# Overflow expert blocks: where the runtime loop of the MoE scales its result and adds it to the accumulator

A Trainium2 kernel in Tile, reviewed for correctness before it was run.

## The reference

~~~python
import math
import jax
import jax.numpy as jnp
from jax import lax
import numpy as np
D_MODEL = 1024
BATCH = 1
SEQ = 1024
DEPTH = 1
GRID_W = 64
CTX_LEN = 256
EPS = 1e-6
MIX_WIDTH = D_MODEL
SSD_INNER = MIX_WIDTH // 2
SSD_HEAD_DIM = 64
SSD_HEADS = SSD_INNER // SSD_HEAD_DIM
SSD_GROUPS = 2
SSD_HEADS_PER_GROUP = SSD_HEADS // SSD_GROUPS
SSD_STATE = 128
CONV_WIDTH = 5
CONV_DIM = SSD_INNER + 2 * SSD_GROUPS * SSD_STATE
CHUNK = 128
DT_MIN = 0.001
DT_MAX = 0.1
ATTN_WIDTH = MIX_WIDTH - SSD_INNER
HEAD_DIM = 64
ATTN_Q_HEADS = ATTN_WIDTH // HEAD_DIM
ATTN_KV_HEADS = 2
Q_PER_KV = ATTN_Q_HEADS // ATTN_KV_HEADS
KV_WIDTH = ATTN_KV_HEADS * HEAD_DIM
WINDOW = 128
BLOCK = 128
ROPE_BASE = 10000.0
IN_COLS = SSD_INNER + CONV_DIM + 2 * SSD_HEADS + ATTN_WIDTH + 2 * KV_WIDTH
N_GROUPS = 4
EXPERTS_PER_GROUP = 8
N_EXPERTS = N_GROUPS * EXPERTS_PER_GROUP
TOP_K = 2
EXPERT_DIM = D_MODEL // 2
MOE_BLOCK = 128
kernel_name = 'hymba_ssd_swa_hmoe_prefix_dit'
def rms_norm(x, gain):
    xf = x.astype(jnp.float32)
    y = xf * lax.rsqrt(jnp.mean(xf * xf, axis=-1, keepdims=True) + EPS)
    return (y * gain).astype(x.dtype)
def _flip(t):
    return jnp.flip(t, axis=1)
def split_projection(p):
    sizes = [SSD_INNER, CONV_DIM, 2 * SSD_HEADS, ATTN_WIDTH, KV_WIDTH, KV_WIDTH]
    return jnp.split(p, np.cumsum(sizes)[:-1].tolist(), axis=-1)
def centred_dwconv(u, w, b):
    out = lax.conv_general_dilated(
        u, w[:, None, :].astype(u.dtype), window_strides=(1,),
        padding=((CONV_WIDTH // 2, CONV_WIDTH // 2),),
        dimension_numbers=('NWC', 'WIO', 'NWC'), feature_group_count=u.shape[-1])
    return out + b.astype(u.dtype)
def ssd_inputs(xbc, dt_raw, conv_w, conv_b, dt_bias):
    b, L = xbc.shape[:2]
    u = jax.nn.silu(centred_dwconv(xbc, conv_w, conv_b))
    xs, bm, cm = jnp.split(u, [SSD_INNER, SSD_INNER + SSD_GROUPS * SSD_STATE], axis=-1)
    xs = xs.reshape(b, L, SSD_HEADS, SSD_HEAD_DIM)
    bm = bm.reshape(b, L, SSD_GROUPS, SSD_STATE)
    cm = cm.reshape(b, L, SSD_GROUPS, SSD_STATE)
    dt = jax.nn.softplus(dt_raw.astype(jnp.float32).reshape(b, L, 2, SSD_HEADS) + dt_bias)
    return xs, bm, cm, dt
def ssd_scan(xs, dt, a, bm, cm, h0, need_y=True):
    f32 = jnp.float32
    b, L = xs.shape[:2]
    nc = L // CHUNK
    G, R, P, N = SSD_GROUPS, SSD_HEADS_PER_GROUP, SSD_HEAD_DIM, SSD_STATE
    xg = xs.astype(f32).reshape(b, nc, CHUNK, G, R, P)
    dtc = dt.astype(f32).reshape(b, nc, CHUNK, G, R)
    bc = bm.astype(f32).reshape(b, nc, CHUNK, G, N)
    a_cs = jnp.cumsum(dtc * a.reshape(G, R), axis=2)
    a_last = a_cs[:, :, -1]
    dtx = dtc[..., None] * xg
    states = jnp.einsum('bcjgn,bcjgr,bcjgrp->bcgrpn', bc, jnp.exp(a_last[:, :, None] - a_cs), dtx)
    def step(h, inp):
        s, al = inp
        return jnp.exp(al)[..., None, None] * h + s, h
    h_final, h_prev = lax.scan(step, h0.astype(f32),
                               (jnp.moveaxis(states, 1, 0), jnp.moveaxis(a_last, 1, 0)))
    if not need_y:
        return None, h_final
    cc = cm.astype(f32).reshape(b, nc, CHUNK, G, N)
    tri = jnp.tril(jnp.ones((CHUNK, CHUNK), dtype=bool))
    seg = a_cs[:, :, :, None] - a_cs[:, :, None, :]
    decay = jnp.exp(jnp.where(tri[:, :, None, None], seg, -jnp.inf))
    cb = jnp.einsum('bcign,bcjgn->bcijg', cc, bc)
    y_diag = jnp.einsum('bcijgr,bcjgrp->bcigrp', cb[..., None] * decay, dtx)
    y_off = jnp.einsum('bcign,cbgrpn->bcigrp', cc, h_prev) * jnp.exp(a_cs)[..., None]
    return (y_diag + y_off).reshape(b, L, SSD_HEADS, P), h_final
def ssd_output(y, xs, z, d_skip, gain):
    b, L = xs.shape[:2]
    y = y + d_skip.astype(jnp.float32)[:, None] * xs.astype(jnp.float32)
    y = y.reshape(b, L, SSD_INNER) * jax.nn.silu(z.astype(jnp.float32))
    return rms_norm(y, gain).astype(z.dtype)
def axial_rope_tables(rows):
    row = jnp.repeat(jnp.arange(rows), GRID_W)
    col = jnp.tile(jnp.arange(GRID_W), rows)
    n_freq = HEAD_DIM // 4
    inv_freq = ROPE_BASE ** (-jnp.arange(n_freq, dtype=jnp.float32) / n_freq)
    ang = jnp.concatenate([row[:, None] * inv_freq, col[:, None] * inv_freq], axis=-1)
    ang = jnp.concatenate([ang, ang], axis=-1)
    return jnp.cos(ang), jnp.sin(ang)
def apply_rope(t, cos, sin):
    half = HEAD_DIM // 2
    rot = jnp.concatenate([-t[..., half:], t[..., :half]], axis=-1)
    return (t * cos[:, None] + rot * sin[:, None]).astype(t.dtype)
def softmax_with_sink(logits, sink):
    full = jnp.concatenate([logits, jnp.broadcast_to(sink, logits.shape[:-1] + (1,))], axis=-1)
    return jax.nn.softmax(full, axis=-1)[..., :-1]
def windowed_attention(q, k, v, k_ctx, v_ctx, sinks):
    f32 = jnp.float32
    b, L = q.shape[:2]
    nb = L // BLOCK
    scale = HEAD_DIM ** -0.5
    qb = q.reshape(b, nb, BLOCK, ATTN_KV_HEADS, Q_PER_KV, HEAD_DIM)
    def band(t):
        tp = jnp.pad(t, ((0, 0), (BLOCK, BLOCK), (0, 0), (0, 0)))
        tp = tp.reshape(b, nb + 2, BLOCK, ATTN_KV_HEADS, HEAD_DIM)
        return jnp.concatenate([tp[:, :-2], tp[:, 1:-1], tp[:, 2:]], axis=2)
    kw, vw = band(k), band(v)
    s_loc = jnp.einsum('bnqhgd,bnkhd->bnhgqk', qb, kw, preferred_element_type=f32) * scale
    blk = jnp.arange(nb)[:, None, None] * BLOCK
    q_pos = blk + jnp.arange(BLOCK)[None, :, None]
    k_pos = blk + jnp.arange(3 * BLOCK)[None, None, :] - BLOCK
    valid = (jnp.abs(k_pos - q_pos) <= WINDOW) & (k_pos >= 0) & (k_pos < L)
    s_loc = jnp.where(valid[None, :, None, None], s_loc, -jnp.inf)
    s_ctx = jnp.einsum('bnqhgd,bkhd->bnhgqk', qb, k_ctx, preferred_element_type=f32) * scale
    sink = sinks.astype(f32).reshape(ATTN_KV_HEADS, Q_PER_KV)[:, :, None, None]
    p = softmax_with_sink(jnp.concatenate([s_loc, s_ctx], axis=-1), sink)
    p_loc = p[..., :3 * BLOCK].astype(v.dtype)
    p_ctx = p[..., 3 * BLOCK:].astype(v.dtype)
    o = (jnp.einsum('bnhgqk,bnkhd->bnqhgd', p_loc, vw)
         + jnp.einsum('bnhgqk,bkhd->bnqhgd', p_ctx, v_ctx))
    return o.reshape(b, L, ATTN_WIDTH)
def context_attention(q_c, k_c, v_c, sinks):
    b, Lc = q_c.shape[:2]
    qg = q_c.reshape(b, Lc, ATTN_KV_HEADS, Q_PER_KV, HEAD_DIM)
    s = jnp.einsum('bqhgd,bkhd->bhgqk', qg, k_c, preferred_element_type=jnp.float32) * HEAD_DIM ** -0.5
    sink = sinks.astype(jnp.float32).reshape(ATTN_KV_HEADS, Q_PER_KV)[:, :, None, None]
    p = softmax_with_sink(s, sink).astype(v_c.dtype)
    return jnp.einsum('bhgqk,bkhd->bqhgd', p, v_c).reshape(b, Lc, ATTN_WIDTH)
def hier_moe(h, w_group, b_group, w_expert, b_expert, w_gate, w_up, w_down):
    f32 = jnp.float32
    n_tok, d = h.shape
    g_prob = jax.nn.softmax((h @ w_group).astype(f32) + b_group, axis=-1)
    g_w, g_idx = lax.top_k(g_prob, 1)
    e_logits = ((h @ w_expert).astype(f32) + b_expert).reshape(n_tok, N_GROUPS, EXPERTS_PER_GROUP)
    e_sel = e_logits[jnp.arange(n_tok), g_idx[:, 0]]
    e_w, e_idx = lax.top_k(jax.nn.softmax(e_sel, axis=-1), TOP_K)
    weights = g_w * e_w / jnp.sum(e_w, axis=-1, keepdims=True)
    expert = g_idx * EXPERTS_PER_GROUP + e_idx
    n_assign = n_tok * TOP_K
    flat_e = expert.reshape(n_assign).astype(jnp.int32)
    flat_tok = jnp.repeat(jnp.arange(n_tok, dtype=jnp.int32), TOP_K)
    flat_w = weights.reshape(n_assign)
    order = jnp.argsort(flat_e)
    sorted_e = flat_e[order]
    counts = jnp.zeros((N_EXPERTS,), jnp.int32).at[flat_e].add(1)
    start = jnp.cumsum(counts) - counts
    padded = (counts + MOE_BLOCK - 1) // MOE_BLOCK * MOE_BLOCK
    ends = jnp.cumsum(padded)
    pstart = ends - padded
    dest = pstart[sorted_e] + jnp.arange(n_assign, dtype=jnp.int32) - start[sorted_e]
    n_blocks = -(-n_assign // MOE_BLOCK) + N_EXPERTS
    n_slots = n_blocks * MOE_BLOCK
    tok_buf = jnp.full((n_slots,), n_tok, jnp.int32).at[dest].set(flat_tok[order])
    w_buf = jnp.zeros((n_slots,), f32).at[dest].set(flat_w[order])
    h_pad = jnp.concatenate([h, jnp.zeros((1, d), h.dtype)], axis=0)
    x_buf = h_pad[tok_buf].reshape(n_blocks, MOE_BLOCK, d)
    blk_e = jnp.searchsorted(ends, jnp.arange(n_blocks, dtype=jnp.int32) * MOE_BLOCK, side='right')
    blk_e = jnp.minimum(blk_e, N_EXPERTS - 1)
    def expert_block(args):
        xb, e = args
        return (jax.nn.silu(xb @ w_gate[e]) * (xb @ w_up[e])) @ w_down[e]
    y_buf = lax.map(expert_block, (x_buf, blk_e)).reshape(n_slots, d)
    out = jax.ops.segment_sum(y_buf.astype(f32) * w_buf[:, None], tok_buf, num_segments=n_tok + 1)
    return out[:n_tok].astype(h.dtype)
def setup_inputs(seed: int = 0) -> dict:
    key = jax.random.key(seed)
    ks = jax.random.split(key, 26)
    f32 = jnp.float32
    def nrm(k, shape, scale):
        return jax.random.normal(k, shape, f32) * scale
    u = jax.random.uniform(ks[10], (DEPTH, 2, SSD_HEADS), f32)
    dt0 = jnp.exp(u * (math.log(DT_MAX) - math.log(DT_MIN)) + math.log(DT_MIN))
    return {
        'x': nrm(ks[0], (BATCH, SEQ, D_MODEL), 1.0),
        'c': nrm(ks[1], (BATCH, D_MODEL), 1.0),
        'ctx': nrm(ks[2], (BATCH, CTX_LEN, D_MODEL), 1.0),
        'c_ctx': nrm(ks[3], (D_MODEL,), 1.0),
        'w_ada': nrm(ks[4], (DEPTH, D_MODEL, 6 * D_MODEL), 0.5 * D_MODEL ** -0.5),
        'b_ada': nrm(ks[5], (DEPTH, 6 * D_MODEL), 0.02),
        'norm1': 1.0 + nrm(ks[6], (DEPTH, D_MODEL), 0.02),
        'w_in': nrm(ks[7], (DEPTH, D_MODEL, IN_COLS), D_MODEL ** -0.5),
        'conv_w': nrm(ks[8], (DEPTH, CONV_WIDTH, CONV_DIM), CONV_WIDTH ** -0.5),
        'conv_b': nrm(ks[9], (DEPTH, CONV_DIM), 0.02),
        'dt_bias': dt0 + jnp.log(-jnp.expm1(-dt0)),
        'a_log': jnp.log(jax.random.uniform(ks[11], (DEPTH, 2, SSD_HEADS), f32, 1.0, 16.0)),
        'd_skip': 1.0 + nrm(ks[12], (DEPTH, SSD_HEADS), 0.1),
        'ssd_norm': 1.0 + nrm(ks[13], (DEPTH, SSD_INNER), 0.02),
        'attn_sinks': nrm(ks[14], (DEPTH, ATTN_Q_HEADS), 1.0),
        'w_out': nrm(ks[15], (DEPTH, MIX_WIDTH, D_MODEL), MIX_WIDTH ** -0.5),
        'norm2': 1.0 + nrm(ks[16], (DEPTH, D_MODEL), 0.02),
        'w_group': nrm(ks[17], (DEPTH, D_MODEL, N_GROUPS), D_MODEL ** -0.5),
        'b_group': nrm(ks[18], (DEPTH, N_GROUPS), 0.01),
        'w_expert': nrm(ks[19], (DEPTH, D_MODEL, N_EXPERTS), D_MODEL ** -0.5),
        'b_expert': nrm(ks[20], (DEPTH, N_EXPERTS), 0.01),
        'w_gate': nrm(ks[21], (DEPTH, N_EXPERTS, D_MODEL, EXPERT_DIM), D_MODEL ** -0.5),
        'w_up': nrm(ks[22], (DEPTH, N_EXPERTS, D_MODEL, EXPERT_DIM), D_MODEL ** -0.5),
        'w_down': nrm(ks[23], (DEPTH, N_EXPERTS, EXPERT_DIM, D_MODEL), EXPERT_DIM ** -0.5),
        'norm_final': 1.0 + nrm(ks[24], (D_MODEL,), 0.02),
    }
def reference(x, c, ctx, c_ctx, w_ada, b_ada, norm1, w_in, conv_w, conv_b, dt_bias, a_log,
              d_skip, ssd_norm, attn_sinks, w_out, norm2, w_group, b_group, w_expert, b_expert,
              w_gate, w_up, w_down, norm_final):
    b, n_tok, d = x.shape
    n_ctx = ctx.shape[1]
    rows = n_tok // GRID_W
    cos, sin = axial_rope_tables(rows)
    h0 = jnp.zeros((b, SSD_GROUPS, SSD_HEADS_PER_GROUP, SSD_HEAD_DIM, SSD_STATE), jnp.float32)
    for layer in range(DEPTH):
        last = layer == DEPTH - 1
        mod_x = jax.nn.silu(c) @ w_ada[layer] + b_ada[layer]
        mod_c = jax.nn.silu(c_ctx) @ w_ada[layer] + b_ada[layer]
        sh1, sc1, g1, sh2, sc2, g2 = jnp.split(mod_x[:, None, :], 6, axis=-1)
        csh1, csc1, cg1, csh2, csc2, cg2 = jnp.split(mod_c, 6, axis=-1)
        hx = rms_norm(x, norm1[layer]) * (1 + sc1) + sh1
        hc = rms_norm(ctx, norm1[layer]) * (1 + csc1) + csh1
        zx, xbc_x, dt_x, qx, kx, vx = split_projection(hx @ w_in[layer])
        zc, xbc_c, dt_c, qc, kc, vc = split_projection(hc @ w_in[layer])
        xs_x, bm_x, cm_x, dtv_x = ssd_inputs(xbc_x, dt_x, conv_w[layer], conv_b[layer], dt_bias[layer])
        xs_c, bm_c, cm_c, dtv_c = ssd_inputs(xbc_c, dt_c, conv_w[layer], conv_b[layer], dt_bias[layer])
        A = -jnp.exp(a_log[layer].astype(jnp.float32))
        y_cf, h_cf = ssd_scan(xs_c, dtv_c[:, :, 0], A[0], bm_c, cm_c, h0, need_y=not last)
        y_cb, h_cb = ssd_scan(_flip(xs_c), _flip(dtv_c[:, :, 1]), A[1], _flip(bm_c), _flip(cm_c), h0,
                              need_y=not last)
        y_xf, _ = ssd_scan(xs_x, dtv_x[:, :, 0], A[0], bm_x, cm_x, h_cf)
        y_xb, _ = ssd_scan(_flip(xs_x), _flip(dtv_x[:, :, 1]), A[1], _flip(bm_x), _flip(cm_x), h_cb)
        ssd_x = ssd_output(y_xf + _flip(y_xb), xs_x, zx, d_skip[layer], ssd_norm[layer])
        qx = apply_rope(qx.reshape(b, n_tok, ATTN_Q_HEADS, HEAD_DIM), cos, sin)
        kx = apply_rope(kx.reshape(b, n_tok, ATTN_KV_HEADS, HEAD_DIM), cos, sin)
        vx = vx.reshape(b, n_tok, ATTN_KV_HEADS, HEAD_DIM)
        kc = kc.reshape(b, n_ctx, ATTN_KV_HEADS, HEAD_DIM)
        vc = vc.reshape(b, n_ctx, ATTN_KV_HEADS, HEAD_DIM)
        attn_x = windowed_attention(qx, kx, vx, kc, vc, attn_sinks[layer])
        x = x + g1 * (jnp.concatenate([ssd_x, attn_x], axis=-1) @ w_out[layer])
        h2 = rms_norm(x, norm2[layer]) * (1 + sc2) + sh2
        moe_x = hier_moe(h2.reshape(b * n_tok, d), w_group[layer], b_group[layer], w_expert[layer],
                         b_expert[layer], w_gate[layer], w_up[layer], w_down[layer])
        x = x + g2 * moe_x.reshape(b, n_tok, d)
        if not last:
            ssd_c = ssd_output(y_cf + _flip(y_cb), xs_c, zc, d_skip[layer], ssd_norm[layer])
            attn_c = context_attention(qc.reshape(b, n_ctx, ATTN_Q_HEADS, HEAD_DIM), kc, vc, attn_sinks[layer])
            ctx = ctx + cg1 * (jnp.concatenate([ssd_c, attn_c], axis=-1) @ w_out[layer])
            h2c = rms_norm(ctx, norm2[layer]) * (1 + csc2) + csh2
            moe_c = hier_moe(h2c.reshape(b * n_ctx, d), w_group[layer], b_group[layer], w_expert[layer],
                             b_expert[layer], w_gate[layer], w_up[layer], w_down[layer])
            ctx = ctx + cg2 * moe_c.reshape(b, n_ctx, d)
    return rms_norm(x, norm_final)
_drawn_inputs = setup_inputs
def setup_inputs(seed=0):
    import zlib
    import numpy as np
    out = dict(_drawn_inputs(seed))
    spreads = {}
    factors = {'ctx': 3.006,
     'norm1': 6.17,
     'conv_b': 5.474,
     'd_skip': 48.432,
     'ssd_norm': 7.989,
     'attn_sinks': 8.0,
     'norm2': 4.794,
     'b_group': 8.0,
     'b_expert': 8.0,
     'norm_final': 8.043}
    for name, (base, spread) in spreads.items():
        noise = np.random.default_rng([zlib.crc32(name.encode()), seed]).standard_normal(out[name].shape)
        drawn = base * np.exp(spread * noise) if base else spread * noise
        out[name] = jnp.asarray(drawn.astype(out[name].dtype))
    for name, factor in factors.items():
        out[name] = (out[name] * factor).astype(out[name].dtype)
    return out
~~~

## The kernel before

This version read memory that it had not written, or went out of bounds:

~~~text
RuntimeError: Attempt to read data for psum tensor py_9668 (id: 449) accessed memory that's potentially conflicting with
  - py_9535 (line 96, id: 447)
~~~

Parts that the change does not touch are left out, as marked.

~~~python
from contextlib import ExitStack
import numpy as np
import concourse.bass as bass
import concourse.tile as tile
from concourse import mybir
from concourse._compat import with_exitstack
F32 = mybir.dt.float32
F32R = mybir.dt.float32r
BF = mybir.dt.bfloat16
I32 = mybir.dt.int32
AF = mybir.ActivationFunctionType
OP = mybir.AluOpType
AX = mybir.AxisListType
P = 128
D = 1024
NT = 1024
NCX = 256
NBX = NT // P
NBC = NCX // P
NB = NBX + NBC
KC = D // P
NE = 32
ED = 512
EPS = 1e-6
V_CT, V_N1, V_BADA, V_CW, V_CB, V_SN, V_AL, V_DTB, V_DSK, V_SNK, V_BR, V_WR = (
    0, 16, 24, 40, 80, 88, 92, 108, 124, 132, 140, 176)
NV = V_WR + KC * 36
C_ID, C_SEL, C_COS, C_SIN, C_U, C_L, C_US, C_LS, C_ONE, C_BL, C_BR, C_SELB, C_IO, C_TOK = (
    0, 128, 130, 386, 642, 770, 898, 1026, 1154, 1282, 1410, 1538, 1666, 1698)
C_FIRST = C_U
NC = 1706
OOB = 1 << 20
NR, NL = 12, 13
AHEAD, WAIT, ZS = 2, 2, (2, 100)
FIXED, MID, REST = 3, 12, 13
ON_POOL = (9, 11)
# ... lines 37 to 66 left out
class Pool:
    def __init__(self, tc, name, side="left"):
        self.p = tc.alloc_tile_pool(name=name, bufs=1, side=side, reuse_waits="tile")
    def __call__(self, shape, name, bufs=1, dt=F32, size=None, tag=None):
# ... lines 71 to 73 left out
        t = self.p.tile([P, size or n], dt, name=name, tag=tag or name, bufs=bufs)
# ... lines 75 to 77 left out
class Kern:
    def __init__(self, ctx, tc, a, out, dbg=None):
# ... lines 80 to 82 left out
        self.cst = ctx.enter_context(tc.tile_pool(name="cst", bufs=1))
        self.sml = ctx.enter_context(tc.tile_pool(name="sml", bufs=4))
        self.ps = ctx.enter_context(tc.tile_pool(name="ps", bufs=1, space=bass.MemoryType.PSUM))
        self.dram = ctx.enter_context(tc.tile_pool(name="dram", bufs=1, space=bass.MemoryType.DRAM))
    def pool(self, name, side="left"):
        return Pool(self.tc, name, side)
    def bank(self, shape, name="b", tag="A"):
# ... lines 90 to 93 left out
        return shaped(self.ps.tile([P, 512], F32, name=name, tag=tag, bufs=2)[:, :n], shape)
    def bank2(self, name="bb"):
        return self.ps.tile([P, 1024], F32, name=name, tag="W", bufs=2)
    def load(self, out, in_, after=None, eng=None):
        i = (eng or self.nc.sync).dma_start(out=out, in_=in_)
        if after is not None:
            self.tc.add_manual_dep(i.ins, after.ins.name, mybir.DependencyInfo(mybir.DependencyClass.Sync, mybir.DependencyReason.DATA), reason="order of loads")
# ... lines 101 to 107 left out
    def setup(self):
        nc, a = self.nc, self.a
        self.C = self.cst.tile([P, NC], F32, name="C")
        self.V = self.cst.tile([P, NV], F32, name="V")
# ... lines 112 to 114 left out
        self.eps = self.cst.tile([P, 1], F32, name="eps")
        nc.vector.memset(self.eps, EPS)
        self.spacer = self.cst.tile([1, 1], F32, name="spacer")
    def setup2(self):
        self.nc.scalar.dma_start(out=self.C[:, C_FIRST:], in_=self.a["consts"][:, C_FIRST:])
        d = lambda nm, sh: self.dram.tile(sh, F32, name=nm)
# ... lines 121 to 130 left out
    def ada_lhs(self):
        nc = self.nc
        self.sT = self.cst.tile([P, KC, 32], F32, name="sT")
# ... lines 134 to 157 left out
    def ada_first(self):
# ... lines 159 to 168 left out
        mod = self.cst.tile([P, 16, 2], F32, name="mod")
# ... lines 170 to 172 left out
        self.A1 = self.cst.tile([P, 8, 2], F32, name="A1")
# ... lines 174 to 197 left out
    def norm_x(self, b0, b1):
        nc = self.nc
        for b in range(b0, b1):
# ... lines 201 to 208 left out
            st = self.sml.tile([P, 2], F32, name="xss")
# ... lines 210 to 386 left out
    def rates(self):
# ... lines 388 to 422 left out
        self.csd = self.dram.tile([2, 64, P], F32, name="csd")
# ... lines 424 to 485 left out
    def ssd_a(self, c):
        nc, C = self.nc, self.C
        v, g_ = nc.vector, nc.gpsimd
        R = []
# ... lines 490 to 508 left out
        M = R[1]
# ... lines 510 to 553 left out
    def keys(self):
# ... lines 555 to 557 left out
        self.identb = self.cst.tile([P, P], BF, name="identb")
        self.band = self.cst.tile([P, 2, P], BF, name="band")
        nc.vector.tensor_copy(self.identb, self.ident)
        nc.vector.tensor_copy(self.band, C[:, C_BL:C_BL + 2 * P].rearrange("p (a b) -> p a b", a=2))
        self.nsk = self.cst.tile([P, 8], F32, name="nsk")
# ... lines 563 to 596 left out
    def scores(self, b, gp, qT):
# ... lines 598 to 602 left out
        st = self.sml.tile([P, 4, 4], F32, name="sst")
# ... lines 604 to 690 left out
    def out_a(self, b):
# ... lines 692 to 695 left out
        st = self.sml.tile([P, 2], F32, name="yss")
# ... lines 697 to 707 left out
    def out_b(self, b, part):
# ... lines 709 to 724 left out
        st = self.sml.tile([P, 2], F32, name="xss")
# ... lines 726 to 781 left out
    def route_init(self):
# ... lines 783 to 788 left out
        self.oo = self.cst.tile([P, NBX, 32], BF, name="oo")
        self.rows = self.cst.tile([P, 2, NBX], I32, name="rows")
        self.cb = self.cst.tile([P, 2, P], BF, name="cb")
# ... lines 792 to 856 left out
    def counts(self):
# ... lines 858 to 861 left out
        self.cnt = self.cst.tile([P, 32], F32, name="cnt")
        nc.vector.tensor_copy(self.cnt, pn)
        self.overflow()
    def overflow(self):
# ... lines 866 to 897 left out
        self.ovf = self.cst.tile([1, 4, 32], I32, name="ovf")
# ... lines 899 to 920 left out
    def table_init(self):
        nc = self.nc
        self.tabt = self.dram.tile([NE * NT, 4], I32, name="tab")
# ... lines 924 to 935 left out
    def moe_bufs(self):
        nc = self.nc
        self.xe = [self.mp([D], "xe%d" % k) for k in range(2)]
        for t in self.xe:
            nc.gpsimd.memset(t, 0.0)
        self.lst = self.mp([NE + 1, 4], "lst", 1, I32)
        self.EV = {}
    def lst_load(self, b):
# ... lines 944 to 946 left out
        else:
            e = self.expert_at(b)
            tv = self.tab.rearrange("(e r) c -> e r c", e=NE)[:, 0:P, :]
            src = tv[e] if isinstance(e, int) else tv[bass.ds(e, 1)].rearrange("o r c -> (o r) c")
        self.nc.sync.dma_start(out=self.lst[:, b, :], in_=src)
    def side(self, k):
        return 1 if k < len(self.order) - 12 and k % (NR + NL) < NR else 0
# ... lines 954 to 964 left out
    def w_split(self, f, eng=None):
        hi, lo = self.mp([D], "wh", 4, F32R), self.mp([D], "wl", 4, F32R)
        self.split(f, hi, lo, eng)
        return hi, lo
    def gather(self, k, lst):
        self.nc.gpsimd.indirect_dma_start(
            out=self.xe[k % 2], out_offset=None, in_=self.h2d[:, :],
            in_offset=bass.IndirectOffsetOnAxis(ap=lst[:, 0:1], axis=0),
            bounds_check=NT - 1, oob_is_err=False)
    def x_t(self, e, out=None, ps=None):
        nc = self.nc
        xv = self.xe[e % 2].rearrange("s (p k) -> s k p", k=8)
        xh, xl = out or (self.mp([8, P], "xh", 2, F32R), self.mp([8, P], "xl", 2, F32R))
        fixed = ps
        for h in range(2):
            ps = self.bank([4, P], name="pxe") if fixed is None else fixed
            for k in range(4):
                nc.tensor.transpose(ps[:, k, :], xv[:, 4 * h + k, :], self.ident)
            s = slice(4 * h, 4 * h + 4)
            nc.scalar.copy(xh[:, s, :], ps)
            nc.vector.tensor_tensor(xl[:, s, :], ps, xh[:, s, :].bitcast(F32), OP.subtract)
        return xh, xl
    def gu(self, j, x, wg, wu, pg, which=(0, 1)):
        nc = self.nc
        for kk in range(2):
            k = 2 * j + kk
            for xp, wp in ((0, 0), (0, 1), (1, 0)):
                for n in which:
                    w = (wg, wu)[n]
                    nc.tensor.matmul(pg[:, n * 512:(n + 1) * 512], x[xp][:, k, :], w[wp][:, kk * 512:(kk + 1) * 512],
                                     start=k == 0 and xp + wp == 0, stop=k == 7 and xp == 1)
    def act(self, pg, s=None, h=None):
        nc = self.nc
        if s is None:
            s, h = self.mp([512], "sg", 2), self.mp([512], "hg", 2)
        nc.scalar.activation(s, pg[:, 0:512], AF.Silu)
        nc.vector.tensor_tensor(h, s, pg[:, 512:1024], OP.mult)
        return h
    def h_t(self, h, t=None, ps=None):
        nc = self.nc
        ps = self.bank([4, P], name="phT", tag="B") if ps is None else ps
        hv = h.rearrange("s (p k) -> s k p", k=4)
        for k in range(4):
            nc.tensor.transpose(ps[:, k, :], hv[:, k, :], self.ident)
        t = self.mp([2, 4, P], "hT", 2, F32R) if t is None else t
        nc.scalar.copy(t[:, 0], ps)
        nc.vector.tensor_tensor(t[:, 1], ps, t[:, 0].bitcast(F32), OP.subtract)
        return t
    def down(self, hT, wd, py, f):
        nc = self.nc
        for hp, wp in ((0, 0), (0, 1), (1, 0)):
            for n in range(2):
                nc.tensor.matmul(py[:, n * 512:(n + 1) * 512], hT[:, hp, f, :], wd[wp][:, n * 512:(n + 1) * 512],
                                 start=f == 0 and hp + wp == 0, stop=f == 3 and hp == 1)
    def y_out(self, py, lst, y=None):
        nc = self.nc
        y = self.mp([D], "ye", 2) if y is None else y
        nc.vector.scalar_tensor_tensor(y, py, lst[:, 2:3].bitcast(F32), self.g2, op0=OP.mult, op1=OP.mult)
        return y
    def y_add(self, y, lst):
        self.nc.gpsimd.indirect_dma_start(
            out=self.acc[:, :], out_offset=bass.IndirectOffsetOnAxis(ap=lst[:, 1:2], axis=0),
            in_=y, in_offset=None, bounds_check=NT + P - 1, oob_is_err=True, compute_op=OP.add)
    def schedule(self):
        st = []
        for p in range(NE):
            apart = p in (MID, MID + 1, REST, NE - 1)
            down = [("down", p - 1, f) for f in range(4)] if p else []
            if apart:
                st += [("hT", p - 1)] + down + [("y", p - 1)]
            if p == REST:
                st += [("rest",)]
            for j in range(4):
                st += [("gu", p, j)]
                if p and not apart and j == 0:
                    st += [("hT", p - 1)] + down[0:2]
                if p and not apart and j == 1:
                    st += down[2:4] + [("y", p - 1)]
                if j == 2:
                    st += [("x", p)]
            st += [("act", p)]
        return st + [("final",), ("hT", NE - 1)] + [("down", NE - 1, f) for f in range(4)] + [("last", NE - 1)]
    def order_of_use(self):
        o = []
        for t in self.steps:
            if t[0] == "gu":
                o += [(t[1], 2 * t[2]), (t[1], 2 * t[2] + 1)]
            elif t[0] == "down":
                o += [(t[1], 8 + t[2])]
            elif t[0] == "rest":
                self.rest_at = len(o)
        return o
    def moe_init(self):
        self.F, self.fn, self.used, self.live = {}, 0, 0, [0, 0]
        self.steps = self.schedule()
        self.order = self.order_of_use()
    def prefetch(self, k):
        while self.fn < min(k, len(self.order)):
            s = self.side(self.fn)
            near = self.rest_at - 2 * NR <= self.used < self.rest_at
            if self.live[s] >= (NL, NR - 2 if near else NR)[s]:
                return
            p, j = self.order[self.fn]
            f = (self.wr if s else self.wl)([D], "wf", (NL, NR)[s])
            self.F[p, j] = self.w_load(self.expert_at(p), j, f)
            self.live[s] += 1
            self.fn += 1
    def chunk(self, p, j):
        self.prefetch(len(self.order))
        assert self.order[self.used] == (p, j)
        self.live[self.side(self.used)] -= 1
        self.used += 1
        return self.w_split(self.F.pop((p, j)), self.nc.gpsimd if j in ON_POOL and p < NE - 1 else None)
    def moe(self):
        blocks = list(range(MID + 1)) + [NE] + list(range(MID + 1, NE))
        at = lambda p: [p, NE] if p == MID else [p]
        X, H, T, Y, Z, G = {}, {}, {}, {}, {}, {}
        done = 0
        def x_ahead(p):
            nonlocal done
            for b in at(p):
                k = blocks.index(b)
                X[b] = self.x_t(k)
                for i in range(done, min(k + 3, NE + 1)):
                    if 4 <= i + 2 < NE + 1:
                        self.lst_load(blocks[i + 2])
                    self.gather(i, self.lst[:, blocks[i], :])
                done = min(k + 3, NE + 1)
        for i in range(3):
            self.lst_load(i)
        for i in range(2):
            self.gather(i, self.lst[:, i, :])
        self.g2 = self.mod_load(self.mp, 3, "g2")
        self.counts()
        self.lst_load(3)
        done = 2
        x_ahead(0)
        for t in self.steps:
            k, p = t[0], t[-1] if len(t) == 2 else t[1] if len(t) > 2 else None
            if k == "gu":
                if t[2] == 0:
                    for b in at(p):
                        G[b] = self.bank2(name="pgu")
                wg, wu = self.chunk(p, 2 * t[2]), self.chunk(p, 2 * t[2] + 1)
                for b in at(p):
                    self.gu(t[2], X[b], wg, wu, G[b])
            elif k == "act":
                for b in at(p):
                    H[b] = self.act(G.pop(b))
            elif k == "x":
                if p + 1 < NE:
                    x_ahead(p + 1)
            elif k == "hT":
                for b in at(p):
                    T[b] = self.h_t(H.pop(b))
                    Y[b] = self.bank2(name="py")
            elif k == "down":
                w = self.chunk(p, 8 + t[2])
                for b in at(p):
                    self.down(T[b], w, Y[b], t[2])
            elif k == "y":
                for b in at(p):
                    Z[b] = self.y_out(Y.pop(b), self.lst[:, b, :])
                    if p != REST - 1:
                        self.y_add(Z.pop(b), self.lst[:, b, :])
            elif k == "rest":
                self.moe_rest()
                for b in list(Z):
                    self.y_add(Z.pop(b), self.lst[:, b, :])
            elif k == "final":
                self.final()
            elif k == "last":
                self.final_rows(Y.pop(p), self.lst[:, p, :])
    def moe_rest(self):
        nc = self.nc
        n = nc.values_load(self.ovf[0:1, 2, 0:1], min_val=0, max_val=16)
        mp = self.mp
        ring = [(self.wr([D], "wf", NR), mp([D], "wh", 4, F32R), mp([D], "wl", 4, F32R)) for k in range(2)]
        xh, xl = mp([8, P], "xh", 2, F32R), mp([8, P], "xl", 2, F32R)
        hT, y = mp([2, 4, P], "hT", 2, F32R), mp([D], "yr", 4, tag="wh")
        sg, hg = mp([512], "sg", 2), mp([512], "hg", 2)
        xe, self.xe = self.xe, [mp([D], "xr", 4, tag="wl")]
        nc.gpsimd.memset(self.xe[0], 0.0)
        lst = self.cst.tile([P, 4], I32, name="lst1")
        pg, py = self.bank2(name="pgu"), self.bank2(name="py")
        pt = self.bank([4, P], name="pxe")
        k = 0
        def chunk(ev, part):
            nonlocal k
            f, hi, lo = ring[k % 2]
            k += 1
            self.w_load(ev, part, f)
            self.split(f, hi, lo)
            return hi, lo
        with self.tc.For_i(1, n) as i:
            ev, rv = self.ovf_regs(i)
            nc.sync.dma_start(out=lst, in_=self.tab[bass.ds(rv, P), :])
            self.gather(0, lst)
            x = self.x_t(0, (xh, xl), pt)
            for j in range(8):
                w = chunk(ev, j)
                self.gu(j // 2, x, w, w, pg, (j % 2,))
            h = self.act(pg, sg, hg)
            self.h_t(h, hT, pt)
            for f in range(4):
                self.down(hT, chunk(ev, 8 + f), py, f)
        self.y_add(self.y_out(py, lst, y), lst)
        self.xe = xe
    def norm_out(self, y):
        nc, v = self.nc, self.nc.vector
        jk = self.fp([D], "junk", 2, BF)
        st = self.sml.tile([P, 2], F32, name="xss")
        nc.scalar.activation(jk, y, AF.Square, accum_out=st[:, 0:1])
        nc.scalar.activation(st[:, 1:2], st[:, 0:1], AF.Sqrt, bias=self.eps, scale=1.0 / D)
        v.reciprocal(st[:, 1:2], st[:, 1:2])
        v.scalar_tensor_tensor(y, y, st[:, 1:2], self.nf, op0=OP.mult, op1=OP.mult)
    def final(self):
        nc = self.nc
        self.wr.close()
        self.fp = self.pool("fin", "right")
        self.nf = self.fp([D], "nf")
        nc.scalar.dma_start(out=self.nf, in_=self.a["norm_final"].to_broadcast([P, D]))
        self.rowsy = self.fp([D], "ya")
        nc.gpsimd.indirect_dma_start(
            out=self.rowsy, out_offset=None, in_=self.acc[:, :],
            in_offset=bass.IndirectOffsetOnAxis(ap=self.lst[:, NE - 1, 1:2], axis=0),
            bounds_check=NT + P - 1, oob_is_err=False)
        ys = [self.fp([D], "yf", 8) for _ in range(NBX)]
        for b in range(NBX):
            nc.sync.dma_start(out=ys[b], in_=self.acc[b * P:(b + 1) * P, :])
        self.ys = ys
    def final_rows(self, py, lst):
        nc, v = self.nc, self.nc.vector
        outw = []
        for b in range(NBX):
            self.norm_out(self.ys[b])
            outw.append(nc.sync.dma_start(out=self.out[b * P:(b + 1) * P, :], in_=self.ys[b]))
        y = self.mp([D], "ye", 2)
        v.scalar_tensor_tensor(y, py, lst[:, 2:3].bitcast(F32), self.g2, op0=OP.mult, op1=OP.mult)
        v.tensor_tensor(y, y, self.rowsy, OP.add)
        self.norm_out(y)
        i = nc.gpsimd.indirect_dma_start(
            out=self.out, out_offset=bass.IndirectOffsetOnAxis(ap=lst[:, 0:1], axis=0),
            in_=y, in_offset=None, bounds_check=NT - 1, oob_is_err=False)
        for o in outw:
            self.tc.add_manual_dep(i.ins, o.ins.name, mybir.DependencyInfo(mybir.DependencyClass.Sync, mybir.DependencyReason.DATA), reason="rows written twice")
        self.fp.close()
    def emit(self):
        self.setup()
        self.pk = self.pool("pk", "right")
        self.hxp, self.w1, self.hcp = self.pool("hx", "right"), self.pool("w1", "right"), self.pool("hc", "right")
        self.ad, self.t1 = self.pool("ad"), self.pool("t1")
        for b in range(4):
            self.load_x(b, self.hxp, "hx", 16)
        self.ada_lhs()
        self.norm_x(0, 4)
        self.ada_first()
        self.modulate(0)
        for b in range(4, NB):
            self.load_x(b, self.hcp, "hc", 4)
        self.setup2()
        for b in range(4):
            self.norm_x(4 + b, 5 + b)
            self.kvdt(b, b + 1)
        self.modulate(1)
        self.wx = self.xbc_w(0)
        ada = self.ada_rest()
        for b in range(4, 8):
            self.kvdt(b, b + 1)
            if b < 6:
                self.norm_x(4 + b, 5 + b)
            if b == 5:
                self.modulate(2)
            next(ada)
        self.kvdt(8, NB)
        self.table_init()
        self.rates()
        self.xbc_all(ada)
        for _ in ada:
            pass
        self.t1.close()
        self.ad.close()
        self.hcp.close()
        self.zp = self.pool("zq", "right")
        self.wz = self.zq_w(0)
        self.sp = self.pool("ssd")
        ssd = self.ssd()
        for sl in range(4):
            for b, _ in enumerate(self.zq(sl)):
                if b % ZS[0] == 0 if sl < 2 else b % ZS[1] < ZS[1] - 1:
                    next(ssd, None)
        self.zp.close()
        self.w1.close()
        self.hxp.close()
        self.ap = self.pool("attn", "right")
        att = self.attention()
        for _ in ssd:
            next(att)
        self.sp.close()
        self.wop = self.pool("wo")
        for _ in range(WAIT):
            next(att)
        for _ in self.wout_load():
            next(att)
        self.oa, self.ol = self.pool("oa"), {}
        for n, _ in enumerate(att):
            if n < 2:
                self.out_load(n)
        self.ap.close()
        self.pk.close()
        self.op = self.pool("out")
        self.wr = self.pool("wr", "right")
        self.moe_init()
        self.out_init()
        self.route_init()
        self.out_all()
        self.op.close()
        self.oa.close()
        self.wop.close()
        self.wl, self.mp = self.pool("wl"), self.pool("moe")
        self.prefetch(NR + NL)
        self.moe_bufs()
        self.tap("rows", self.rows.bitcast(F32))
        self.moe()
        self.mp.close()
        self.wl.close()
def prep(i):
    f = lambda n: np.ascontiguousarray(np.asarray(i[n]))
    g = lambda n: f(n)[0]
    col = lambda v: v.reshape(-1, P).T
    row = lambda v: np.broadcast_to(v.reshape(1, -1), (P, v.size))
    v = np.zeros((P, NV), np.float32)
    v[:, V_CT:V_CT + 16] = np.stack([col(f("c")[0]), col(f("c_ctx"))], 2).reshape(P, 16)
    v[:, V_N1:V_N1 + 8] = col(g("norm1"))
    v[:, V_BADA:V_BADA + 16] = col(g("b_ada")[:2 * D])
    v[:, V_CW:V_CW + 40] = g("conv_w").reshape(5, 8, P).transpose(2, 1, 0).reshape(P, 40)
    v[:, V_CB:V_CB + 8] = col(g("conv_b"))
    v[:, V_SN:V_SN + 4] = col(g("ssd_norm"))
    v[:, V_AL:V_AL + 16] = row(g("a_log"))
    v[:, V_DTB:V_DTB + 16] = row(g("dt_bias"))
    v[:, V_DSK:V_DSK + 8] = row(g("d_skip"))
    v[:, V_SNK:V_SNK + 8] = row(g("attn_sinks").reshape(2, 2, 2).transpose(1, 2, 0))
    v[:, V_BR:V_BR + 36] = row(np.concatenate([g("b_group"), g("b_expert")]))
    wr = np.concatenate([g("w_group"), g("w_expert")], 1)
    v[:, V_WR:] = wr.reshape(KC, P, 36).transpose(1, 0, 2).reshape(P, KC * 36)
    w = g("w_in")
    z, xbc, dt, q, k, vv = np.split(w, np.cumsum([512, 1024, 16, 512, 128]), axis=1)
    kv = np.concatenate([k, vv, dt], 1)
    zq = np.concatenate([z, q], 1)
    wo = g("w_out")
    wo = np.concatenate([wo[:512].reshape(4, P, D),
                         wo[512:].reshape(2, 4, 64, D).transpose(1, 0, 2, 3).reshape(4, P, D)], 0)
    c_ = np.ascontiguousarray
    return {
        "x": f("x")[0], "ctx": f("ctx")[0], "w_ada": g("w_ada"), "b_ada": g("b_ada").reshape(1, -1),
        "vecs": v, "consts": constants(),
        "w_xbc": c_(xbc.reshape(KC, P, 8, P).transpose(2, 1, 0, 3)),
        "w_kvd": c_(kv.reshape(KC, P, 272).transpose(1, 0, 2)),
        "w_zq": c_(zq.reshape(KC, P, 4, 256).transpose(2, 1, 0, 3)),
        "w_out": c_(wo.transpose(1, 0, 2)),
        "norm2": g("norm2").reshape(1, D), "norm_final": f("norm_final").reshape(1, D),
        "w_gate": g("w_gate"), "w_up": g("w_up"), "w_down": g("w_down"),
    }
@with_exitstack
def tile_hymba_layer(ctx, tc, a, out):
    K = Kern(ctx, tc, a, out)
    K.emit()
def kernel(**inputs):
    import concourse.bacc as _bacc
    from concourse.bass_utils import run_bass_kernel_spmd as _run
    arrays = prep(inputs)
    nc = _bacc.Bacc("TRN2", target_bir_lowering=False, num_devices=1)
    a = {n: nc.dram_tensor(f"in_{n}", v.shape, mybir.dt.from_np(v.dtype), kind="ExternalInput").ap()
         for n, v in arrays.items()}
    out = nc.dram_tensor("out_0", (NT, D), F32, kind="ExternalOutput").ap()
    with tile.TileContext(nc) as tc:
        tile_hymba_layer(tc, a, out)
    r = _run(nc, [{f"in_{n}": v for n, v in arrays.items()}], core_ids=[0])
    return r.results[0]["out_0"].reshape(1, NT, D)
~~~

## The change

The static MoE schedule runs one 128-row block for each of the 32 experts and one extra block. `moe_rest` handles whatever overflow remains, in a runtime loop over the table `ovf`. Each trip loads a row list, gathers the tokens, streams the expert's twelve weight chunks through a two-deep ring, and computes gate, up and down. The change makes scaling by the routing weight and `g2`, and the accumulating scatter into `acc`, part of every trip, so each overflow block adds its own rows and an empty overflow list adds nothing.

~~~diff
--- before.py
+++ after.py
@@ -1167,9 +1167,9 @@
             h = self.act(pg, sg, hg)
             self.h_t(h, hT, pt)
             for f in range(4):
                 self.down(hT, chunk(ev, 8 + f), py, f)
-        self.y_add(self.y_out(py, lst, y), lst)
+            self.y_add(self.y_out(py, lst, y), lst)
         self.xe = xe
     def norm_out(self, y):
         nc, v = self.nc, self.nc.vector
         jk = self.fp([D], "junk", 2, BF)
~~~

## The check

The check is the build for the chip, then a run in the instruction-level simulator with its race detector on. The run must end, and the outputs must be finite and agree with the reference within bounds. The ways it can end:

A. it passes
B. a data race: two accesses to the same memory (SBUF, PSUM or DRAM) that nothing orders, a PSUM bank conflict among them
C. a semaphore race: a wait that different increments can meet, or an increment or clear that is not ordered with a wait and can change what the wait sees
D. deadlock or hang: instructions wait on each other for ever, whether the build finds the cycle, the simulator stops, or the run times out
E. NaN or inf turns up in an output or on the way
F. wrong values: finite, but they differ from the reference by more than the check allows
G. a read of memory that was never written or still holds another tile's data, or an access out of bounds
H. the build refuses the kernel: no space, an operand or instruction that the hardware rules do not allow, or a check of the builder such as low-precision accumulation
I. the chip stops the program with an error

## The review, before the run

**What the earlier error says.** In `moe_rest`, `py` is written only by `self.down(...)` inside `with self.tc.For_i(1, n) as i:`. The old `y_out(py, lst, y)` stood after the loop. The refused read found bytes still owned by an earlier `py`, so `py` had not been written, which means the loop made no trip on this input (n ≤ 1). `lst` ("lst1"), loaded only in the loop, was equally unwritten. With two or more trips, the old form would also have added only the last block.

**After the change, no trips.** The reads of `py`, `lst` and `y` are all inside the loop and are skipped. What remains of `moe_rest` is the load of `n`, the memset of `xr` and the restoring of `self.xe`. `pg`, `py`, `pt`, `sg`, `hg`, `hT`, `y` and the ring tiles have no access after the loop, so nothing reads stale bytes. The next tiles in those slots are written first: `gu` of expert 13 starts with `start=k == 0 and xp + wp == 0`.

**After the change, one or more trips.**
- `py`: each bank starts at `f == 0` and ends at `f == 3`. `y_out` reads it afterwards in the same trip, ordered by Tile. The next trip's first matmul comes after the back-edge barrier.
- `lst`: loaded by `nc.sync.dma_start` and read by the gather, `y_out` and `y_add`. It is overwritten only in the next trip, after the barrier.
- `acc`: trips are separated by the back edge, which must have the DMA complete before semaphores are reset. Adds outside the loop go through the same tracked DRAM tile. The Trainium skill's DMA page warns that concurrent accumulates lose updates; here they are ordered.
- Repeated indices in one scatter would lose addends. A token occurs once per expert, and the bound `NT + P - 1` leaves 128 spare rows for padding. The table fill is not shown.
- `xr`: one tile, and both `gather(0, ...)` and `x_t(0, ...)` index `0 % 2`. Zeroed before the loop, so rows skipped by the bounds check stay finite.

**Slots.**
- Tag "wh" has 4: two ring tiles plus `y`. Tag "wl" has 4: two ring tiles plus `xr`. Both fit.
- `y` is now first written in the loop, as `hT`, `sg` and the ring already are, so this adds no new kind of allocation.
- `y` does not use "ye". That matters because `Z[12]` and `Z[32]` hold both "ye" slots until after `moe_rest`.
- Tag "W" has 2: `pg` and `py`. At `p == REST` the schedule finishes `hT`, `down` and `y` of expert 12 before `("rest",)`, so both earlier `py` tiles have been consumed. `G[13]` is taken afterwards.
- "wf" on the right: `NR - 2 if near else NR` leaves two slots for the ring.

**PSUM.** `pt` serves both halves of `x_t` and then `h_t`. Each overwrite waits for the two readers. `scalar_tensor_tensor` has one PSUM tensor input, `py`; `g2` is in SBUF. This respects the PSUM page's limit of one PSUM tensor input for a VectorE instruction.

**Later steps, not reached before.** The last twelve chunks (eight of expert 31's gate/up, four of its down) satisfy `k >= len(order) - 12`, so they use `wl`, and `self.wr.close()` in `final` is safe. `final_rows` orders the double write of `out` by explicit dependencies. Numerics are unchanged: split high/low float32r products and a float32 accumulate.

**Least trust.** The step over a loop that is not entered: slot waits for `pg`, `py` and the ring are first needed inside the body, and the following tiles must still be ordered behind the earlier readers. Tile owns that ordering and no line here overrides it. The remaining doubt is the stretch from expert 13 to the end, which the earlier run never reached, and its agreement with the reference.

Chances: A 82%, B 4%, C 1%, D 2%, E 1%, F 5%, G 3%, H 1%, I 1%.

Forecast: A.

## The result

The version passed the check.

## Why

Two runs differ only in the indentation of `self.y_add(self.y_out(py, lst, y), lst)`. With the line after the loop, the simulator refused a read of `py_9668` because its bytes could still belong to `py_9535`. With the line inside the loop, the check passes. That pair decides the explanation.

**The read of `py`.** In `moe_rest`, `py` comes from `self.bank2(name="py")` and its only writer is `self.down(hT, chunk(ev, 8 + f), py, f)` in the body of `with self.tc.For_i(1, n) as i:`. If the loop had made a trip, `py` would have been written and the old read would have found its own data. The refusal therefore points to n ≤ 1 on this input. The writer and the reader now run in the same trips, and neither runs when there is none. `lst`, loaded only in the body, gains the same protection.

**Half of the move would not do.** With `y_out` inside and `y_add` outside, a loop without trips leaves `y` unwritten when the scatter reads it. With several trips, only the last block would reach `acc`. Not run.

**The slot of `y`.** `y` is `mp([D], "yr", 4, tag="wh")`, next to two ring tiles, so three of four slots are in use. Suppose it used the two-slot tag "ye". In code order, `("y", 12)` first writes `Z[12]` and `Z[32]`, and their adds are held back by `if p != REST - 1`. `moe_rest` then needs a "ye" slot, and only after it do the held adds stand. The write in `moe_rest` would wait for the releases of `Z[12]` and `Z[32]`, while their held adds accumulate into `acc` and so depend on the loop's own scatter into `acc`, which is a deadlock at build. Not run.

**The ring slots.** `rest_at` is 13 × 12 = 156. The last chunk before it has index 155, and its prefetch runs with `used` = 155, so `near` holds and the right side is capped at 10. The live tiles there are 155 to 161 and 175 to 177. Consuming 155 leaves nine of twelve, so two ring tiles fit.

Without the `NR - 2` cap, eleven would stay live, with their splits after `moe_rest` in code order. The second ring tile, first written in `moe_rest`, would wait for one of those later splits. Not run.

**The PSUM slots.** Tag "W" has two. Blocks 12 and 32 read their `py` tiles in the `("y", 12)` step, before `("rest",)`. `pg` and `py` of `moe_rest` follow, and `G[13]` comes after them. A skipped loop leaves no later reader of `pg` or `py`, and `gu` writes `G[13]` first with `start=k == 0 and xp + wp == 0`.

**What the evidence does not settle.** The passing run very probably skipped the body as well. The load of `lst` at the row from `ovf_regs`, the gather through it, the sums in `py` in several trips, the loop's own scatter and the order of trips on `acc` rest on reading only; they count as not run. The value of `n` is printed nowhere, and `overflow`, `ovf_regs` and the filling of the table are left out above.

## On a chip

The DMA page of the Trainium skill says that another write to the same bytes that lands between an accumulating DMA's read and its write is lost, and that the ordering a kernel author has is the earlier DMA's completion semaphore. The scatters into `acc` outside `moe_rest` therefore rest on waits that were checked in the simulator only, and nothing shown is a run on a chip. From the code and the earlier error, an input that makes the loop take a trip is open on the simulator as well.

## The review in hindsight

The forecast was right. The deciding step was the first one: "`py` had not been written, which means the loop made no trip on this input (n ≤ 1)". It turned the tool message into a trip count. The review then listed most of the tiles whose reads are now skipped (`xh` and `xl`, among others, are missing) and said that the next tiles in those slots are written first, showing it for the tile that `gu` of expert 13 writes.

The choice of tag for `y` was also closed by the held "ye" tiles `Z[12]` and `Z[32]`, a place where a deadlock could have hidden.

Two points are thin. "leaves two slots for the ring" was read off the cap and not counted; the count gives nine live tiles at `("rest",)`, so the conclusion stands. The section on one or more trips agrees with the lines shown, but the review did not say that, by its own deduction, a pass on this input would not run the body which that section describes.

## What to carry to other kernels

When a tile is written only inside a loop with a runtime bound, no read of it may run when the write has not; check the case of no trips first. Where each trip makes a result of its own, check that the whole chain of consumers is in the body, down to the last store or scatter, since a remainder left outside reads an unwritten tile when there is no trip and keeps only the last result when there are several. A simulator pass on an input that skips the loop shows that skipping worked there, and of the body shows no more than that it builds, so such a loop also needs a test on an input that enters it at least twice.
